# A change to a kernel

A Trainium2 kernel in Tile. Each change is traced through the code before it is run; then its result is given, and at the end why.

## The inputs

From the reference program:

~~~python
D_MODEL = 1024
BATCH = 1
SEQ = 256
DEPTH = 1
MOBA_HEAD_DIM = 64
MOBA_HEADS = (D_MODEL // 2) // MOBA_HEAD_DIM
MOBA_WIDTH = MOBA_HEADS * MOBA_HEAD_DIM
MOBA_BLOCK = 256
MOBA_TOPK = 3
Q_BLOCK = 128
GLA_HEADS = 4
GLA_VAL_DIM = (D_MODEL // 2) // GLA_HEADS
GLA_KEY_DIM = GLA_VAL_DIM // 2
GLA_VWIDTH = GLA_HEADS * GLA_VAL_DIM
GLA_KWIDTH = GLA_HEADS * GLA_KEY_DIM
GLA_GATE_RANK = 16
GLA_GATE_TAU = 16.0
GLA_CHUNK = 64
MIX_WIDTH = MOBA_WIDTH + GLA_VWIDTH
IN_COLS = 3 * MOBA_WIDTH + 2 * GLA_KWIDTH + 2 * GLA_VWIDTH + GLA_GATE_RANK
D_FF = 256 * ((8 * D_MODEL // 3 + 255) // 256)
CONV_WIDTH = 3
ROPE_THETA = 10000.0
EPS = 1e-6
MIX_WIDTH_2 = 256
CONV_K = 3
GMLP_GROUPS = 4
GMLP_CHUNK = 128
HEAD_DIM = 64
SB_HEADS = MIX_WIDTH_2 // HEAD_DIM
FOX_HEADS = MIX_WIDTH_2 // HEAD_DIM
N_BRANCH = 4
FFN_HIDDEN = -(-8 * D_MODEL // (3 * 256)) * 256
N_IN = sum(IN_SPLIT_SIZES)
_drawn_inputs = setup_inputs
def setup_inputs(seed=0):
    out = dict(first_inputs(seed))
    for name, value in second_inputs(seed + 1).items():
        if name != "x":
            out[name + "_2"] = value
    return out
def setup_inputs(seed=0):
    import zlib
    import numpy as np
    out = dict(_drawn_inputs(seed))
    spreads = {}
    factors = {'gla_norm_g': 4.744,
     'ffn_norm_g': 3.013,
     'conv_b': 3.082,
     'gmlp_ln_g_2': 5.066,
     'gmlp_ln_b_2': 22.05,
     'fox_q_norm_g_2': 7.994,
     'fox_k_norm_g_2': 8.0,
     'b_spatial_2': 2.783,
     'norm_ffn_g_2': 2.798}
    for name, (base, spread) in spreads.items():
        noise = np.random.default_rng([zlib.crc32(name.encode()), seed]).standard_normal(out[name].shape)
        drawn = base * np.exp(spread * noise) if base else spread * noise
        out[name] = __import__('jax').numpy.asarray(drawn.astype(out[name].dtype))
    for name, factor in factors.items():
        out[name] = (out[name] * factor).astype(out[name].dtype)
    return out
~~~

## The kernel

This version passes the check below. Parts that the changes do not touch are left out, as marked.

~~~python
from contextlib import ExitStack
import numpy as np
import concourse.bass as bass
import concourse.tile as tile
from concourse import mybir
from concourse._compat import with_exitstack
F32 = mybir.dt.float32
F32R = mybir.dt.float32r
BF = mybir.dt.bfloat16
I32 = mybir.dt.int32
AF = mybir.ActivationFunctionType
ALU = mybir.AluOpType
AX = mybir.AxisListType
PSUM = bass.MemoryType.PSUM
D, T, FF = 1024, 256, 2816
KD, KF = D // 128, FF // 128
EPS = 1e-6
NEG = -1.0e30
CHUNK = 64
AHEAD = 4
WARM = 14
LEVELS = (1, 2, 4, 8, 16, 32)
N_PIECES = 12 + 4 + 22 + 11 + 11 + 16 + 4 + 4 + 22 + 11
_SM = {}
_n = 0
for _name, _w in (("g_attn", 8), ("g_ffn", 8), ("g_fin", 8), ("g_mix", 8), ("g_ffn2", 8),
                  ("w_glr", 128), ("g_gla", 4), ("conv_w", 132), ("conv_b", 44), ("conv2", 6), ("ln_g", 256),
                  ("ln_b", 256), ("b_s", 256), ("fq_g", 1), ("fk_g", 1), ("f_b", 1),
                  ("w_s", 512), ("w_f", 32)):
    _SM[_name] = (_n, _w)
    _n += _w
SM_W = _n
SM_FIRST = 40
_CS = {}
# ... lines 35 to 39 left out
CS_W = _n
@with_exitstack
def block_kernel(ctx: ExitStack, tc: tile.TileContext, xT, wst, sm_d, cs_d, lv_d, gup_d, out, dbg=None):
    nc = tc.nc
    V, S, G, PE = nc.vector, nc.scalar, nc.gpsimd, nc.tensor
    dbg = dbg or {}
    def pool(name, bufs, **kw):
        return tc.tile_pool(name=name, bufs=bufs, reuse_waits="tile", **kw)
    const = ctx.enter_context(tc.tile_pool(name="const", bufs=1))
    raws = ctx.enter_context(tc.tile_pool(name="raws", bufs=3))
    parts = ctx.enter_context(tc.tile_pool(name="parts", bufs=5))
    resid = ctx.enter_context(tc.tile_pool(name="resid", bufs=1))
    mmp = ctx.enter_context(tc.tile_pool(name="mmp", bufs=4, space=PSUM))
    atp = ctx.enter_context(tc.tile_pool(name="atp", bufs=4, space=PSUM))
    def mm_tile():
        return mmp.tile([128, 512], F32, name="mm", tag="mm")
    def at_tile():
        return atp.tile([128, 512], F32, name="at", tag="at")
    def f32(ap):
        return ap.bitcast(F32)
    X = resid.tile([128, KD, T], F32, name="X")
    sm = const.tile([128, SM_W], F32, name="sm")
    cs = const.tile([128, CS_W], F32, name="cs")
    lv = const.tile([128, len(LEVELS), 64], I32, name="lv")
    gup = const.tile([17, 256], F32, name="gup")
    nc.scalar.dma_start(out=sm[:, :SM_FIRST], in_=sm_d[:, :SM_FIRST])
    def load_x(a, b):
        nc.sync.dma_start(out=X[:, a:b, :], in_=xT[:, a:b, :])
    def late_loads():
        nc.sync.dma_start(out=cs, in_=cs_d)
        nc.sync.dma_start(out=sm[:, SM_FIRST:], in_=sm_d[:, SM_FIRST:])
        nc.sync.dma_start(out=lv, in_=lv_d)
        nc.sync.dma_start(out=gup, in_=gup_d)
    def par(name):
        o, w = _SM[name]
        return sm[:, o:o + w]
    def cst(name):
        o, w = _CS[name]
        return cs[:, o:o + w]
    ident = cst("ident")
    ones = const.tile([128, 128], F32, name="ones")
    V.memset(ones, 1.0)
    warm = const.tile([128, 1], F32, name="warm")
# ... lines 83 to 86 left out
    nones = const.tile([128, 128], F32, name="nones")
    V.memset(nones, -1.0)
    class Stream:
        def __init__(self):
            self.loaded, self.split, self.used = 0, 0, 0
            self.raw, self.hl = {}, {}
        def load_to(self, n, first=False):
            while self.loaded < min(n, N_PIECES):
                i = self.loaded
                self.raw[i] = raws.tile([128, 2048], F32, name="raw", tag="raw")
                if first:
                    for c in (0, 512):
                        nc.sync.dma_start(out=self.raw[i][:, c:c + 512], in_=wst[i][:, c:c + 512])
# ... lines 100 to 105 left out
        def split_to(self, n):
            while self.split < min(n, 2 * N_PIECES):
                i, h = divmod(self.split, 2)
                self.load_to(i + 3)
                hi = parts.tile([128, 1024], F32R, name="hi", tag="hi")
                lo = parts.tile([128, 1024], F32R, name="lo", tag="lo")
# ... lines 112 to 118 left out
        def tiles(self, n=1):
            h, t = divmod(self.used, 8)
            assert t + n <= 8
            self.split_to(h + AHEAD)
            self.used += n
            self.hl.pop(h - 1, None)
            hi, lo = self.hl[h]
            return hi[:, t * 128:(t + n) * 128], lo[:, t * 128:(t + n) * 128]
    st = Stream()
    load_x(0, 1)
    st.load_to(1, first=True)
    st.load_to(2)
    late_loads()
    identb = const.tile([128, 128], BF, name="identb")
    V.tensor_copy(identb, ident)
    causalb = const.tile([128, 128], BF, name="causalb")
    V.tensor_copy(causalb, cst("causal"))
    def mm3(ps, lh, ll, rh, rl, start, stop, **kw):
        PE.matmul(ps, lh, rh, start=start, stop=False, **kw)
        PE.matmul(ps, lh, rl, start=False, stop=False, **kw)
        PE.matmul(ps, ll, rh, start=False, stop=stop, **kw)
    def fm(ps, xh, xl, ks, start=True, stop=True, **kw):
        ks = list(ks)
        for n, k in enumerate(ks):
            wh, wl = st.tiles()
            mm3(ps, wh, wl, xh[:, k, :], xl[:, k, :], start and n == 0, stop and n == len(ks) - 1, **kw)
    def fm_pair(ps, xh, xl):
        for n, (a, k) in enumerate([(a, k) for a in range(2) for k in range(KD - 1)] + [(0, KD - 1), (1, KD - 1)]):
            wh, wl = st.tiles()
            mm3(ps[:, a * T:(a + 1) * T], wh, wl, xh[:, k, :], xl[:, k, :], n == 0, k == KD - 1,
                skip_group_check=True)
    def tm(dests, xh, xl):
        ws = [st.tiles(2) for _ in range(KD)]
        for i, ps in enumerate(dests):
            t = slice(i * 128, (i + 1) * 128)
            for k, (wh, wl) in enumerate(ws):
                mm3(ps, xh[:, k, t], xl[:, k, t], wh, wl, k == 0, k == KD - 1)
    def split_from(h, l, src):
        S.copy(h, src)
        V.tensor_tensor(l, src, f32(h), op=ALU.subtract)
    def bcast(cols, n, width, wk):
        b = wk.tile([128, n, width], F32, name="bc", tag="bc", bufs=2)
        V.tensor_copy(b, cols[:, :, None].to_broadcast([128, n, width]))
        return b.rearrange("p n w -> p (n w)")
    def rstd_cols(ssq, n, scale, wk):
        v, r, t = (wk.tile([128, n], F32, name=m, tag=m, bufs=4) for m in ("rv", "rc", "rt"))
        V.tensor_scalar(v, ssq, scale, EPS, op0=ALU.mult, op1=ALU.add)
        S.activation(r, v, AF.Sqrt)
        V.reciprocal(r, r)
        V.tensor_tensor(t, r, r, op=ALU.mult)
        V.tensor_tensor(t, t, v, op=ALU.mult)
        V.tensor_scalar(t, t, -0.5, 1.5, op0=ALU.mult, op1=ALU.add)
        V.tensor_tensor(r, r, t, op=ALU.mult)
        return r
    def token_sums(rows):
        ps = at_tile()
        for i in range(2):
            PE.matmul(ps[:, i:i + 1], rows[:, i * 128:(i + 1) * 128], ones[:, 0:1], start=True, stop=True)
        return ps[:, 0:2]
    def spread(r, wk):
        pb = at_tile()
        for i in range(2):
            b = bcast(r[:, i:i + 1], 1, 128, wk)
            PE.matmul(pb[:, i * 128:(i + 1) * 128], b, ident, start=True, stop=True)
        rb = wk.tile([128, T], F32, name="rb", tag="rb", bufs=2)
        S.copy(rb, pb[:, :T])
        return rb
    class SumSq:
        def __init__(self, wk, tag):
            self.wk, self.n = wk, 0
            self.s = wk.tile([128, T], F32, name="ss" + tag, tag="ss" + tag, bufs=1)
        def add(self, src, scale=1.0):
            if self.n == 0:
                S.activation(self.s, src, AF.Square, scale=scale)
            else:
                q = self.wk.tile([128, T], F32, name="sq", tag="sq", bufs=3)
                S.activation(q, src, AF.Square, scale=scale)
                G.tensor_tensor(self.s, self.s, q, op=ALU.add)
            self.n += 1
    def scaled(k, g, xh, xl):
        S.activation(xh[:, k, :], X[:, k, :], AF.Identity, scale=g[:, k:k + 1])
        V.scalar_tensor_tensor(xl[:, k, :], X[:, k, :], g[:, k:k + 1], f32(xh[:, k, :]), op0=ALU.mult,
                               op1=ALU.subtract)
    def normed(rb, g, xh, xl, wk):
        for k in range(KD):
            t = wk.tile([128, T], F32, name="xt", tag="xt", bufs=3)
            V.tensor_tensor(t, X[:, k, :], rb, op=ALU.mult)
            S.activation(xh[:, k, :], t, AF.Identity, scale=g[:, k:k + 1])
            V.scalar_tensor_tensor(xl[:, k, :], t, g[:, k:k + 1], f32(xh[:, k, :]), op0=ALU.mult,
                                   op1=ALU.subtract)
    bigs = ctx.enter_context(tc.tile_pool(name="bigs", bufs=1))
    def new_x():
        return (bigs.tile([128, KD, T], F32R, name="xh", tag="xh"), bigs.tile([128, KD, T], F32R, name="xl", tag="xl"))
    def new_y():
        return (bigs.tile([128, KD, T], F32R, name="yh", tag="yh"), bigs.tile([128, KD, T], F32R, name="yl", tag="yl"))
    nwk = ctx.enter_context(tc.tile_pool(name="nwk", bufs=1))
    bg = []
    def pump(n=1):
        for _ in range(n):
            for g in list(bg):
                try:
                    next(g)
                    break
                except StopIteration:
                    bg.remove(g)
    def drain(*gs):
        for g in (gs or list(bg)):
            for _ in g:
                pass
            if g in bg:
                bg.remove(g)
    def log_sig(z, wk, tag, shape, n=2):
        a = wk.tile(shape, F32, name=tag, tag=tag, bufs=n)
        S.activation(a, z, AF.Abs)
        S.activation(a, a, AF.Exp, scale=-1.0)
        S.activation(a, a, AF.Ln, bias=1.0)
        return a
    def softmax_pv(scs, pts, scale, wk, vs_, done):
        Ps = []
        for hd in range(2):
            sc = scs[hd]
            mx = wk.tile([128, 2], F32, name="mx", tag="mx", bufs=4)
            V.tensor_reduce(mx[:, 0:1], sc[:, 0:128], axis=AX.X, op=ALU.max)
            V.tensor_reduce(mx[:, 1:2], sc[:, 128:384], axis=AX.X, op=ALU.max)
            V.tensor_scalar(mx, mx, -scale, None, op0=ALU.mult)
            P = wk.tile([128, 384], F32, name="P", tag="P", bufs=3)
            sums = wk.tile([128, 2], F32, name="sums", tag="sums", bufs=4)
            for i, c in ((0, slice(0, 128)), (1, slice(128, 384))):
                S.activation(P[:, c], sc[:, c], AF.Exp, bias=mx[:, i:i + 1], scale=scale, accum_out=sums[:, i:i + 1])
            V.reciprocal(sums, sums)
            for i, c in ((0, slice(0, 128)), (1, slice(128, 384))):
                if hd:
                    V.tensor_scalar(P[:, c], P[:, c], sums[:, i:i + 1], None, op0=ALU.mult)
                else:
                    S.activation(P[:, c], P[:, c], AF.Copy, scale=sums[:, i:i + 1])
            Ps.append(P)
            yield
        PTs = []
        for hd in range(2):
            for j in range(3):
                PE.transpose(pts[hd][:, j * 128:(j + 1) * 128], Ps[hd][:, j * 128:(j + 1) * 128], ident)
            PT = wk.tile([128, 384], F32, name="PT", tag="PT", bufs=3)
            S.copy(PT, pts[hd][:, 0:384])
            PTs.append(PT)
            yield
        po = pts[0]
        for hd in range(2):
            o = po[hd * 64:(hd + 1) * 64, :T]
            PE.matmul(o, vs_[hd][0], PTs[hd][:, 0:256], start=True, stop=False, skip_group_check=True)
            PE.matmul(o[:, 128:256], vs_[hd][1], PTs[hd][:, 256:384], start=False, stop=True, skip_group_check=True)
        yield
        done(po[:, :T])
        yield
    class Boundary:
        def __init__(self, g, sums=None):
            self.g = g
            self.h, self.l = new_y()
            self.ss = SumSq(nwk, "a")
            self.s2, self.g2 = (SumSq(nwk, "b"), sums) if sums is not None else (None, None)
        def add(self, d, ps):
            V.tensor_tensor(X[:, d, :], X[:, d, :], ps, op=ALU.add)
            scaled(d, self.g, self.h, self.l)
            self.ss.add(X[:, d, :])
            if self.s2 is not None:
                self.s2.add(X[:, d, :], scale=self.g2[:, d:d + 1])
        def finish(self):
            r = rstd_cols(token_sums(self.ss.s), 2, 1.0 / D, nwk)
            self.r1 = r
            if self.s2 is not None:
                rr = nwk.tile([128, 2], F32, name="rr")
                V.tensor_tensor(rr, r, r, op=ALU.mult)
                V.tensor_tensor(rr, rr, token_sums(self.s2.s), op=ALU.mult)
                r2 = rstd_cols(rr, 2, 1.0 / D, nwk)
                r = nwk.tile([128, 2], F32, name="r12")
                V.tensor_tensor(r, self.r1, r2, op=ALU.mult)
            self.r = r
            self.rb = spread(r, nwk)
        def normed(self):
            self.xh, self.xl = new_x()
            normed(self.rb, self.g, self.xh, self.xl, nwk)
    with pool("first", 1) as wk:
        ss = SumSq(nwk, "a")
        xh, xl = new_x()
        for k in range(KD):
            scaled(k, par("g_attn"), xh, xl)
            if k == 0:
                st.split_to(1)
        for k in range(KD):
            ss.add(X[:, k, :])
        gqk = wk.tile([128, 4, T], F32, name="gqk", tag="u4")
        gq, gk = gqk[:, 0:2], gqk[:, 2:4]
        pss = []
        for n in range(2):
            pss.append(mm_tile())
            if n == 0:
                fm_pair(pss[-1], xh, xl)
                r = rstd_cols(token_sums(ss.s), 2, 1.0 / D, nwk)
                rb = spread(r, nwk)
            else:
                for j in range(2):
                    fm(pss[-1][:, j * T:(j + 1) * T], xh, xl, range(KD))
        rbb = rb[:, None, :].to_broadcast([128, 2, T])
        V.scalar_tensor_tensor(gq, pss[0].rearrange("p (a t) -> p a t", a=2), 0.125, rbb, op0=ALU.mult, op1=ALU.mult)
        V.tensor_tensor(gk, pss[1].rearrange("p (a t) -> p a t", a=2), rbb, op=ALU.mult)
        yh, yl = new_y()
        cosr = wk.tile([128, T], F32, name="cosr")
        sinr = wk.tile([128, T], F32, name="sinr")
        V.tensor_tensor(cosr, cst("cos"), rb, op=ALU.mult)
        V.tensor_tensor(sinr, cst("sin"), rb, op=ALU.mult)
        wgh = wk.tile([128, 128], F32R, name="wgh")
        wgl = wk.tile([128, 128], F32R, name="wgl")
        split_from(wgh, wgl, par("w_glr"))
        pg = at_tile()
        for k in range(KD):
            mm3(pg[:16, :T], wgh[:, k * 16:(k + 1) * 16], wgl[:, k * 16:(k + 1) * 16], xh[:, k, :], xl[:, k, :],
                k == 0, k == KD - 1)
        glr = wk.tile([17, T], F32, name="glr")
        V.memset(glr, 1.0)
        V.tensor_tensor(glr[:16], pg[:16, :T], rb[:16], op=ALU.mult)
        AT = wk.tile([128, 2, 4, 128], F32, name="AT")
        OFF = wk.tile([128, 4, 128], F32, name="OFF")
        gv = wk.tile([128, 2, 512], F32, name="gv")
        sg = wk.tile([128, 4, T], F32, name="sg")
        Gc = wk.tile([128, 2, T], F32, name="Gc")
        def gla():
            la = wk.tile([128, 2, 256], F32, name="la", tag="E", bufs=2)
            pz = at_tile()
            for i in range(2):
                PE.matmul(pz[:, i * 256:(i + 1) * 256], glr[:, i * 128:(i + 1) * 128], gup, start=True, stop=True)
            pzv = pz.rearrange("p (i f) -> p i f", i=2)
            l1 = log_sig(pzv, wk, "Dl", [128, 2, 256])
            V.scalar_tensor_tensor(la, pzv, 0.0, l1, op0=ALU.min, op1=ALU.subtract)
            yield
            pG = at_tile()
            for a in range(2):
                for i in range(2):
                    PE.matmul(pG[:, a * 256 + i * 128:a * 256 + (i + 1) * 128], la[:, i, a * 128:(a + 1) * 128],
                              cst("tri16"), start=True, stop=True)
            S.copy(Gc.rearrange("p a t -> p (a t)"), pG)
            yield
            gf, qf, kf = (t.rearrange("p a t -> p (a t)") for t in (Gc, gq, gk))
            qk = wk.tile([128, 512], F32, name="qk", tag="Kl", bufs=2)
            V.tensor_tensor(qk, qf, kf, op=ALU.mult)
# ... lines 362 to 366 left out
            dg = wk.tile([128, 8], F32, name="dg")
# ... lines 368 to 371 left out
            Qb = [wk.tile([128, 2, 2, 2, 64], F32, name=f"Qb{n}") for n in range(2)]
            for q_ in Qb:
                G.memset(q_, 0.0)
            for n, h in enumerate(LEVELS):
                Dl = wk.tile([128, 512], F32, name="Dl", tag="Dl", bufs=2)
# ... lines 377 to 381 left out
                E = wk.tile([128, 512], F32, name="E", tag="E", bufs=2)
                S.activation(E, Dl, AF.Exp)
                Kl = wk.tile([128, 512], F32, name="Kl", tag="Kl", bufs=2)
                G.tensor_tensor(Kl, kf, E, op=ALU.mult)
                qv, ev = (t.rearrange("p (x n two h) -> p x n two h", x=4, two=2, h=h) for t in (qf, E))
                Q = Qb[n % 2]
# ... lines 388 to 396 left out
                        PE.matmul(pmv[:, i, a, :], Kl[:, a * 256 + i * 128:a * 256 + (i + 1) * 128],
                                  Q[:, a, i].rearrange("p e u -> p (e u)"), start=True, stop=True)
                yield
                o = AT.rearrange("p i e (n two h) -> p (i e) n two h", two=2, h=h)[:, :, :, 1, :]
                V.copy_predicated(o, lv[:, n, None, :].to_broadcast([128, 8, 64]).rearrange(
                    "p e (n h) -> p e n h", h=h), pm.rearrange("p (e n h) -> p e n h", e=8, h=h))
                yield
            gc = Gc.rearrange("p a (i c t) -> p (a i) c t", i=2, c=2)
            last = gc[:, :, 0, 63:64]
            Dl = wk.tile([128, 512], F32, name="Dl", tag="Dl", bufs=2)
            dc = Dl.rearrange("p (x c t) -> p x c t", c=2, t=64)
            V.tensor_tensor(dc[:, :, 0, :], last.to_broadcast([128, 4, 64]), gc[:, :, 0, :], op=ALU.subtract)
            V.tensor_copy(dc[:, :, 1, :], gc[:, :, 1, :])
            E = wk.tile([128, 512], F32, name="E", tag="E", bufs=2)
            S.activation(E, Dl, AF.Exp)
            ec = E.rearrange("p (x c t) -> p x c t", c=2, t=64)
            kc, qc = (t.rearrange("p a (i c t) -> p (a i) c t", i=2, c=2) for t in (gk, gq))
            Kl = wk.tile([128, 512], F32, name="Kl", tag="Kl", bufs=2)
            kl = Kl.rearrange("p (x t) -> p x t", t=128)[:, :, :64]
            V.tensor_tensor(kl, kc[:, :, 0, :], ec[:, :, 0, :], op=ALU.mult)
            Q = Qb[0]
            for hd in range(2):
                rows = slice(hd * 64, (hd + 1) * 64)
                V.tensor_tensor(Q[rows, :, :, hd, :].rearrange("p a i t -> p (a i) t"), qc[rows, :, 1, :],
                                ec[rows, :, 1, :], op=ALU.mult)
            yield
            pm = at_tile()
            pmv = pm.rearrange("p (i a u) -> p i a u", i=2, a=2)
            for i in range(2):
                for a in range(2):
                    PE.matmul(pmv[:64, i, a, :], kl[:, a * 2 + i, :], Q[:, a, i].rearrange("p e u -> p (e u)"),
                              start=True, stop=True)
            yield
            S.copy(AT.rearrange("p i e t -> p (i e) t")[:64, :, 64:], pm[:64].rearrange("p (e u) -> p e u", e=8))
            ga = Gc.rearrange("p a (c t) -> p a c t", c=4)
            lasts = ga[:, :, :, 63:64]
            l01 = wk.tile([128, 2, 1], F32, name="l01")
            V.tensor_tensor(l01, lasts[:, :, 0, :], lasts[:, :, 1, :], op=ALU.add)
            Dl = wk.tile([128, 512], F32, name="Dl", tag="Dl", bufs=2)
            d4 = Dl.rearrange("p (a c t) -> p a c t", a=2, c=4)
            V.tensor_tensor(d4[:, :, 0, :], l01.to_broadcast([128, 2, 64]), ga[:, :, 0, :], op=ALU.subtract)
            V.tensor_tensor(d4[:, :, 1, :], lasts[:, :, 1, :].to_broadcast([128, 2, 64]), ga[:, :, 1, :],
                            op=ALU.subtract)
            V.tensor_copy(d4[:, :, 2, :], ga[:, :, 2, :])
            V.tensor_tensor(d4[:, :, 3, :], lasts[:, :, 2, :].to_broadcast([128, 2, 64]), ga[:, :, 3, :], op=ALU.add)
            E = wk.tile([128, 512], F32, name="E", tag="E", bufs=2)
            S.activation(E, Dl, AF.Exp)
            e2 = E.rearrange("p (a t) -> p a t", a=2)
            Kl = wk.tile([128, 512], F32, name="Kl", tag="Kl", bufs=2)
            k2 = Kl.rearrange("p (a t) -> p a t", a=2)[:, :, :128]
            V.tensor_tensor(k2, gk[:, :, :128], e2[:, :, :128], op=ALU.mult)
            Q2 = wk.tile([128, 2, 2, 128], F32, name="Q2")
            G.memset(Q2, 0.0)
            for hd in range(2):
                rows = slice(hd * 64, (hd + 1) * 64)
                V.tensor_tensor(Q2[rows, :, hd, :], gq[rows, :, 128:], e2[rows, :, 128:], op=ALU.mult)
            yield
            pm = at_tile()
            for a in range(2):
                PE.matmul(pm[:, a * 256:(a + 1) * 256], k2[:, a, :], Q2[:, a].rearrange("p e t -> p (e t)"),
                          start=True, stop=True)
            S.copy(OFF.rearrange("p e t -> p (e t)"), pm)
            yield
        def gla_out():
            oT = wk.tile([128, 4, T], F32, name="oT", tag="u4")
            ssq = at_tile()
            for e2_ in range(2):
                po = at_tile()
                for e in (2 * e2_, 2 * e2_ + 1):
                    o = po[:, (e % 2) * 256:(e % 2 + 1) * 256]
                    v = slice(e * 128, (e + 1) * 128)
                    PE.matmul(o[:, :128], gv[:, 0, v], AT[:, 0, e, :], start=True, stop=True)
                    PE.matmul(o[:, 128:], gv[:, 0, v], OFF[:, e, :], start=True, stop=False)
                    PE.matmul(o[:, 128:], gv[:, 1, v], AT[:, 1, e, :], start=False, stop=True)
                yield
                dst = oT[:, 2 * e2_:2 * e2_ + 2, :].rearrange("p e t -> p (e t)")
                S.copy(dst, po)
                sq = wk.tile([128, 512], F32, name="osq", tag="E", bufs=2)
                S.activation(sq, po, AF.Square)
                yield
                for e in (2 * e2_, 2 * e2_ + 1):
                    for i in range(2):
                        PE.matmul(ssq[:, e * 2 + i:e * 2 + i + 1],
                                  sq[:, (e % 2) * 256 + i * 128:(e % 2) * 256 + (i + 1) * 128], ones[:, 0:1],
                                  start=True, stop=True)
                yield
            r = rstd_cols(ssq[:, :8], 8, 1.0 / 128, wk)
            S.activation(sg, sg, AF.Silu)
            for e2_ in range(2):
                pb = at_tile()
                for n in range(4):
                    c = e2_ * 4 + n
                    b = bcast(r[:, c:c + 1], 1, 128, wk)
                    PE.matmul(pb[:, n * 128:(n + 1) * 128], b, ident, start=True, stop=True)
                yield
                o = oT[:, 2 * e2_:2 * e2_ + 2, :].rearrange("p e t -> p (e t)")
                V.tensor_tensor(o, o, pb, op=ALU.mult)
                for e in (2 * e2_, 2 * e2_ + 1):
                    V.scalar_tensor_tensor(oT[:, e, :], oT[:, e, :], par("g_gla")[:, e:e + 1], sg[:, e, :],
                                           op0=ALU.mult, op1=ALU.mult)
                    split_from(yh[:, 4 + e, :], yl[:, 4 + e, :], oT[:, e, :])
                yield
        qb = wk.tile([128, 4, 2, T], F32, name="qb")
        kT = wk.tile([128, 4, T], F32, name="kT")
        mv = wk.tile([128, 2, 512], F32, name="mv")
        def rotary(ps, a, is_q):
            p, b, c = (wk.tile([128, T], F32, name=n, tag=n, bufs=2) for n in ("rop", "rob", "roc"))
            S.copy(p, ps[:, :T])
            for o, i in ((0, 64), (64, 0)):
                V.tensor_tensor(b[o:o + 64, :], p[i:i + 64, :], sinr[i:i + 64, :], op=ALU.mult)
            G.tensor_tensor(c, p, cosr, op=ALU.mult)
            if is_q:
                G.tensor_tensor(c, c, b, op=ALU.add)
                for hd in range(2):
                    S.activation(qb[:, a, hd, :], c, AF.Copy, scale=cst("rhead")[:, hd:hd + 1])
            else:
                G.tensor_tensor(kT[:, a, :], c, b, op=ALU.add)
        def moba(a):
            pss = []
            for hd in range(2):
                ps = at_tile()
                for i, c, n in ((0, 0, 128), (1, 128, 256)):
                    PE.matmul(ps[:, c:c + n], qb[:, a, hd, i * 128:(i + 1) * 128], kT[:, a, :n],
                              start=True, stop=False, skip_group_check=True)
                    PE.matmul(ps[:, c + n - 128:c + n], identb, causalb, start=False, stop=True,
                              skip_group_check=True)
                pss.append(ps)
            yield
            vs_ = []
            for hd in range(2):
                v = slice((2 * a + hd) * 64, (2 * a + hd + 1) * 64)
                vs_.append((mv[:, 0, v], mv[:, 1, v]))
            yield from softmax_pv(pss, pss, 0.125, wk, vs_, lambda p: split_from(yh[:, a, :], yl[:, a, :], p))
        def values_into(dst):
            for c in range(2):
                ps = mm_tile()
                tm([ps[:, :256], ps[:, 256:]], xh, xl)
                for i in range(2):
                    S.activation(dst[:, i, c * 256:(c + 1) * 256], ps[:, i * 256:(i + 1) * 256], AF.Copy,
                                 scale=r[:, i:i + 1])
                pump(4)
        g_gla = gla()
        bg.append(g_gla)
        values_into(mv)
        g_moba = [moba(a) for a in range(4)]
        for a in range(4):
            for is_q in (True, False):
                ps = mm_tile()
                fm(ps[:, :T], xh, xl, range(KD))
                rotary(ps, a, is_q)
                pump(2)
            bg.append(g_moba[a])
        values_into(gv)
        drain(g_gla)
        g_go = gla_out()
        bg.append(g_go)
        for e in range(4):
            ps = mm_tile()
            fm(ps[:, :T], xh, xl, range(KD))
            V.tensor_tensor(sg[:, e, :], ps[:, :T], rb, op=ALU.mult)
            pump(3)
        drain(*g_moba)
        if "ya" in dbg:
            drain(g_go)
            for k in range(KD):
                t = wk.tile([128, T], F32, name="dbgt")
                V.tensor_tensor(t, f32(yh[:, k, :]), f32(yl[:, k, :]), op=ALU.add)
                nc.sync.dma_start(out=dbg["ya"][:, k, :], in_=t)
        accs = [mm_tile() for _ in range(4)]
        for half in range(2):
            for d in range(KD):
                a = accs[d // 2]
                fm(a[:, (d % 2) * T:(d % 2 + 1) * T], yh, yl, range(4 * half, 4 * half + 4),
                   start=(half == 0 and d % 2 == 0), stop=(half == 1), skip_group_check=True)
                if half and d % 2:
                    if d == 1:
                        nb_ = Boundary(par("g_ffn"))
                    for e in (d - 1, d):
                        nb_.add(e, a[:, (e % 2) * T:(e % 2 + 1) * T])
                pump(2)
            drain(g_go)
    if "x1" in dbg:
        nc.sync.dma_start(out=dbg["x1"], in_=X)
    def gated_ffn(nb, emit, finish):
        with pool("ffn", 1) as wk:
            hh = wk.tile([128, KF, T], F32R, name="hh")
            hl = wk.tile([128, KF, T], F32R, name="hl")
            held = []
            def hidden(ps, j):
                split_from(hh[:, j, :], hl[:, j, :], emit(ps, j, wk))
            for j in range(KF):
                ps = mm_tile()
                if j == 0:
                    fm_pair(ps, nb.h, nb.l)
                    nb.finish()
                    nb.normed()
                else:
                    x = (nb.h, nb.l) if j < 2 else (nb.xh, nb.xl)
                    for half in range(2):
                        fm(ps[:, half * T:(half + 1) * T], *x, range(KD))
                if j < 2:
                    t = wk.tile([128, 2, T], F32, name="held", tag="held", bufs=2)
                    V.tensor_tensor(t, ps.rearrange("p (a t) -> p a t", a=2),
                                    nb.rb[:, None, :].to_broadcast([128, 2, T]), op=ALU.mult)
                    hidden(t.rearrange("p a t -> p (a t)"), j)
                else:
                    hidden(ps, j)
            for d in range(KD):
                ps = mm_tile()
                fm(ps[:, :T], hh, hl, range(KF))
                finish(d, ps[:, :T], wk)
    def conv_emit(ps, j, wk):
        w = par("conv_w").rearrange("p (j t) -> p j t", t=3)
        b = par("conv_b")
        c = []
        for half in range(2):
            n = half * KF + j
            p = ps[:, half * T:(half + 1) * T]
            t = wk.tile([128, T], F32, name="cv", tag="cv", bufs=4)
            S.activation(t, p, AF.Identity, bias=b[:, n:n + 1], scale=w[:, n, 2:3])
            V.scalar_tensor_tensor(t[:, 1:], p[:, :T - 1], w[:, n, 1:2], t[:, 1:], op0=ALU.mult, op1=ALU.add)
            V.scalar_tensor_tensor(t[:, 2:], p[:, :T - 2], w[:, n, 0:1], t[:, 2:], op0=ALU.mult, op1=ALU.add)
            c.append(t)
        S.activation(c[0], c[0], AF.Silu)
        V.tensor_tensor(c[0], c[0], c[1], op=ALU.mult)
        return c[0]
    ggm = const.tile([128, KD], F32, name="ggm")
    V.tensor_tensor(ggm, par("g_fin"), par("g_mix"), op=ALU.mult)
    holder = []
    def first_end(d, ps, wk):
        if not holder:
            holder.append(Boundary(ggm, par("g_fin")))
        holder[0].add(d, ps)
    gated_ffn(nb_, conv_emit, first_end)
    nb_ = holder[0]
    with pool("second", 1) as wk:
        yh, yl = new_x()
        fr = [wk.tile([128, 2, T], F32, name="fr", tag="t2", bufs=4) for _ in range(2)]
        pss = []
        for n in range(2):
            pss.append(mm_tile())
            if n == 0:
                fm_pair(pss[-1], nb_.h, nb_.l)
                nb_.finish()
            else:
                for j in range(2):
                    fm(pss[-1][:, j * T:(j + 1) * T], nb_.h, nb_.l, range(KD))
        for n, ps in enumerate(pss):
            V.tensor_tensor(fr[n], ps.rearrange("p (a t) -> p a t", a=2),
                            nb_.rb[:, None, :].to_broadcast([128, 2, T]), op=ALU.mult)
        xh, xl, rb, r = nb_.h, nb_.l, nb_.rb, nb_.r
        rbb = rb[:, None, :].to_broadcast([128, 2, T])
        rsq = wk.tile([128, T], F32, name="rsq")
        V.tensor_tensor(rsq, rb, rb, op=ALU.mult)
        ws = wk.tile([128, 4, 128], F32, name="ws")
        G.affine_select(out=ws, in_=par("w_s").rearrange("p (g t) -> p g t", g=4), pattern=[[0, 4], [1, 128]],
                        compare_op=ALU.is_ge, fill=0.0, base=0, channel_multiplier=-1)
        wfh = wk.tile([128, 32], F32R, name="wfh")
        wfl = wk.tile([128, 32], F32R, name="wfl")
        split_from(wfh, wfl, par("w_f"))
        pf = at_tile()
        for k in range(KD):
            mm3(pf[:4, :T], wfh[:, k * 4:(k + 1) * 4], wfl[:, k * 4:(k + 1) * 4], xh[:, k, :], xl[:, k, :],
                k == 0, k == KD - 1)
        zf = wk.tile([4, T], F32, name="zf")
        V.tensor_tensor(zf, pf[:4, :T], rb[:4], op=ALU.mult)
        V.tensor_scalar(zf, zf, par("f_b")[:4], None, op0=ALU.add)
        l1 = log_sig(zf, wk, "lzf", [4, T], 1)
        V.scalar_tensor_tensor(zf, zf, 0.0, l1, op0=ALU.min, op1=ALU.subtract)
# ... lines 666 to 668 left out
        lf = wk.tile([128, 2, 4], F32, name="lf")
        V.tensor_copy(lf.rearrange("p i h -> p (i h)"), pl[:, :8])
        lfb = wk.tile([128, 2, 4, 128], F32, name="lfb")
# ... lines 672 to 677 left out
        Fq = wk.tile([128, 8], F32, name="Fq")
        V.tensor_copy(Fq, pF[:, :8])
        def proj():
            ps = mm_tile()
            for j in range(2):
                fm(ps[:, j * T:(j + 1) * T], xh, xl, range(KD))
                pump(2)
            return ps.rearrange("p (c t) -> p c t", c=2)
        q4 = wk.tile([128, 2, 2, 2, T], F32, name="q4", tag="u8a")
        G.memset(q4, 0.0)
        qf, qs = q4[:, 0], q4[:, 1]
        kv4 = wk.tile([128, 4, 2, T], F32, name="kv4", tag="u8b")
        kfx, ks, vfx, vs = (kv4[:, n] for n in range(4))
        def head_norm(src, g, dst, scale, bd):
            sq = wk.tile([128, 512], F32, name="hsq", tag="hsq", bufs=1)
# ... lines 693 to 707 left out
            gs = wk.tile([128, 1], F32, name="gs", tag="gs", bufs=2)
# ... lines 709 to 717 left out
        def fox(a):
            pss, lgs, vs_ = [], [], []
            for hd in range(2):
                e = 2 * a + hd
                ps = at_tile()
                for i, c, n in ((0, 0, 128), (1, 128, 256)):
# ... lines 724 to 732 left out
                    PE.matmul(ps[:, c + n - 128:c + n], identb, causalb, start=False, stop=True,
                              skip_group_check=True)
                pss.append(ps)
                yield
                lg = wk.tile([128, 384], F32, name="lg", tag="lg", bufs=2)
                V.tensor_scalar(lg[:, :128], ps[:, :128], Fq[:, e:e + 1], None, op0=ALU.add)
                V.tensor_scalar(lg[:, 128:], ps[:, 128:384], Fq[:, 4 + e:5 + e], None, op0=ALU.add)
                lgs.append(lg)
                v = slice(e * 64, (e + 1) * 64)
                vs_.append((vfx[:, 0, v], vfx[:, 1, v]))
                yield
            yield from softmax_pv(lgs, pss, 1.0, wk, vs_, lambda p: split_from(yh[:, 6 + a, :], yl[:, 6 + a, :], p))
        def stick(a):
            strict = cst("strict")[:, None, :].to_broadcast([128, 2, 128])
            if True:
# ... lines 748 to 751 left out
                w0 = wk.tile([128, 2, 256], F32, name="w0", tag="w0", bufs=1)
                w1 = wk.tile([128, 2, 128], F32, name="w1", tag="w1", bufs=1)
                n0 = wk.tile([128, 2, 256], F32, name="n0", tag="n0", bufs=1)
                n1 = wk.tile([128, 2, 128], F32, name="n1", tag="n1", bufs=1)
# ... lines 756 to 783 left out
                yield
                split_from(yh[:, 4 + a, :], yl[:, 4 + a, :], po[:, :T])
                yield
        def spatial(u, vt):
            ln_g, ln_b = par("ln_g"), par("ln_b")
            S.activation(vt, vt, AF.Gelu_apprx_tanh)
            S.activation(u, u, AF.Gelu_apprx_tanh)
            yield
            mv_ = wk.tile([128, 2, 2], F32, name="mv_")
            for i in range(2):
                bn = wk.tile([128, 6], F32, name="bn", tag="bn", bufs=2)
# ... lines 795 to 803 left out
            yield
            bs = par("b_s").rearrange("p (c t) -> p c t", c=2)
            for c in range(2):
                pm = at_tile()
# ... lines 808 to 813 left out
                t = wk.tile([128, 2, 128], F32, name="mx2", tag="mx2", bufs=2)
# ... lines 815 to 817 left out
                V.tensor_tensor(tf, tf, u[:, c, :], op=ALU.mult)
                split_from(yh[:, 2 + c, :], yl[:, 2 + c, :], tf)
                yield
        bg.append(head_norm(fr[0], par("fq_g"), qf, 0.125, True))
        bg.append(head_norm(fr[1], par("fk_g"), kfx, 1.0, False))
        def values(dst):
            ps = mm_tile()
            tm([ps[:, :256], ps[:, 256:]], xh, xl)
            for i in range(2):
                S.activation(dst[:, i, :], ps[:, i * 256:(i + 1) * 256], AF.Copy, scale=r[:, i:i + 1])
            pump(4)
        values(vfx)
        bg.extend([fox(0), fox(1)])
        ps = proj()
        for hd in range(2):
# ... lines 833 to 835 left out
        V.tensor_tensor(ks, ps, rbb, op=ALU.mult)
        values(vs)
        bg.extend([stick(0), stick(1)])
        w3 = par("conv2").rearrange("p (c t) -> p c t", t=3)
        ps = proj()
        cc = wk.tile([128, 2, T], F32, name="cc", tag="t2", bufs=4)
        V.tensor_tensor(cc, ps, rsq[:, None, :].to_broadcast([128, 2, T]), op=ALU.mult)
        ps = proj()
        V.tensor_tensor(cc, cc, ps, op=ALU.mult)
        cy = wk.tile([128, 2, T], F32, name="cy", tag="t2", bufs=4)
# ... lines 846 to 852 left out
        V.tensor_tensor(cy, cy, ps, op=ALU.mult)
        split_from(yh[:, 0:2, :], yl[:, 0:2, :], cy)
        vt = wk.tile([128, 2, T], F32, name="vt", tag="t2", bufs=4)
        values(vt)
        ps = proj()
        u = wk.tile([128, 2, T], F32, name="u", tag="t2", bufs=4)
        V.tensor_tensor(u, ps, rbb, op=ALU.mult)
        bg.append(spatial(u, vt))
        rb1 = spread(nb_.r1, nwk)
        for k in range(KD):
            V.scalar_tensor_tensor(X[:, k, :], X[:, k, :], par("g_fin")[:, k:k + 1], rb1, op0=ALU.mult, op1=ALU.mult)
        if "x2" in dbg:
            nc.sync.dma_start(out=dbg["x2"], in_=X)
        mh = wk.tile([128, KD, T], F32R, name="mh", tag="u8a")
        ml = wk.tile([128, KD, T], F32R, name="ml", tag="u8b")
        gates = {}
        def gate(d):
            gates[d] = wk.tile([128, 4, T], F32, name="gate", tag="gate", bufs=4)
            for n2 in range(2):
                ps = proj()
                g = gates[d][:, 2 * n2:2 * n2 + 2, :]
                V.tensor_tensor(g, ps, rbb, op=ALU.mult)
        def branch(d):
            g = gates.pop(d)
            S.activation(g, g, AF.Sigmoid)
            for n2 in range(2):
                ps = mm_tile()
                for n in (2 * n2, 2 * n2 + 1):
                    fm(ps[:, (n % 2) * T:(n % 2 + 1) * T], yh, yl, (2 * n, 2 * n + 1))
                t = g[:, 2 * n2:2 * n2 + 2, :]
                V.tensor_tensor(t, t, ps.rearrange("p (c t) -> p c t", c=2), op=ALU.mult)
            V.tensor_tensor(g[:, 0:2, :], g[:, 0:2, :], g[:, 2:4, :], op=ALU.add)
            V.tensor_tensor(g[:, 0, :], g[:, 0, :], g[:, 1, :], op=ALU.add)
            split_from(mh[:, d, :], ml[:, d, :], g[:, 0, :])
        LAG = 3
        for d in range(LAG):
            gate(d)
        drain()
        if "yb" in dbg:
            for k in range(KD):
                t = wk.tile([128, T], F32, name="dbgt")
                V.tensor_tensor(t, f32(yh[:, k, :]), f32(yl[:, k, :]), op=ALU.add)
                nc.sync.dma_start(out=dbg["yb"][:, k, :], in_=t)
        for d in range(KD):
# ... lines 897 to 899 left out
        for d in range(KD):
            ps = mm_tile()
            fm(ps[:, :T], mh, ml, range(KD))
            if d == 0:
                nb_ = Boundary(par("g_ffn2"))
            nb_.add(d, ps[:, :T])
    if "x3" in dbg:
        nc.sync.dma_start(out=dbg["x3"], in_=X)
    def swiglu_emit(ps, j, wk):
        t = wk.tile([128, T], F32, name="cv", tag="cv", bufs=4)
        S.activation(t, ps[:, :T], AF.Silu)
        V.tensor_tensor(t, t, ps[:, T:], op=ALU.mult)
        return t
    def second_end(d, ps, wk):
        V.tensor_tensor(X[:, d, :], X[:, d, :], ps, op=ALU.add)
        nc.sync.dma_start(out=out[:, d, :], in_=X[:, d, :])
    gated_ffn(nb_, swiglu_emit, second_end)
    assert st.used == 16 * N_PIECES, st.used
def _constants():
    c = np.zeros((128, CS_W), np.float32)
    def put(name, a):
        o, w = _CS[name]
        c[:, o:o + w] = a
# ... lines 923 to 943 left out
def _tiles(w):
    k, n = w.shape
    return w.reshape(k // 128, 128, n // 128, 128).transpose(2, 0, 1, 3)
def _pieces(t):
    t = t.reshape(-1, 16, 128, 128)
    return t.transpose(0, 2, 1, 3).reshape(-1, 128, 2048)
def _first(t):
    t = t.reshape(-1, 8, 128, 128)
    a, b = t[0], t[1]
    return np.concatenate([a[:7], b[:7], a[7:], b[7:], t[2:].reshape(-1, 128, 128)])
def _halves(t):
    return t.reshape(8, 8, 128, 2, 2, 32).transpose(0, 1, 2, 4, 3, 5)
def _tokens(w):
    k, n = w.shape
    return w.reshape(k // 128, 128, n // 256, 256).transpose(2, 1, 0, 3).reshape(-1, 128, 2048)
def _rows(v):
    return v.reshape(-1, 128).T
def _layout(i):
    i = {k: np.asarray(v) for k, v in i.items()}
    sm = np.zeros((128, SM_W), np.float32)
    def put(name, a):
        o, w = _SM[name]
        sm[:, o:o + w] = a
    w = i["w_in"][0]
    w2 = i["w_in_2"][0]
    put("g_attn", _rows(i["attn_norm_g"][0]))
    put("g_ffn", _rows(i["ffn_norm_g"][0]))
    put("g_fin", _rows(i["final_norm_g"]))
    put("g_mix", _rows(i["norm_mix_g_2"][0]))
    put("g_ffn2", _rows(i["norm_ffn_g_2"][0]))
    put("g_gla", i["gla_norm_g"][0].T)
    put("conv_w", i["conv_w"][0].reshape(3, 44, 128).transpose(2, 1, 0).reshape(128, 132))
    put("conv_b", _rows(i["conv_b"][0]))
# ... lines 977 to 981 left out
    put("fq_g", np.tile(i["fox_q_norm_g_2"][0], 2)[:, None])
    put("fk_g", np.tile(i["fox_k_norm_g_2"][0], 2)[:, None])
# ... lines 984 to 987 left out
    def cols(m, a, n):
        return m[:, a:a + n]
    up, fin = i["w_ffn_up"][0], i["w_ffn_in_2"][0]
    def paired(m):
        t = _tiles(m).reshape(2, KF, KD, 128, 128)
        return t.transpose(1, 0, 2, 3, 4)
# ... lines 994 to 1002 left out
    for d in range(lag):
        seq.append(g[d])
    for d in range(8):
        if d + lag < 8:
            seq.append(g[d + lag])
        seq.append(b[d])
    parts = [
        _pieces(_first(_tiles(cols(w, 1536, 512)))),
# ... lines 1011 to 1036 left out
def kernel(**inputs):
    import concourse.bacc as _bacc
    from concourse.bass_utils import run_bass_kernel_spmd as _run
    arrays = _layout(inputs)
    nc = _bacc.Bacc("TRN2", target_bir_lowering=False, num_devices=1)
    args = [nc.dram_tensor(n, a.shape, mybir.dt.from_np(a.dtype), kind="ExternalInput").ap() for n, a in arrays.items()]
    o = nc.dram_tensor("out", (128, KD, T), F32, kind="ExternalOutput").ap()
    with tile.TileContext(nc) as tc:
        block_kernel(tc, *args, o)
    r = _run(nc, [arrays], core_ids=[0])
    got = np.asarray(r.results[0]["out"])
    return np.ascontiguousarray(got.transpose(1, 0, 2).reshape(D, T).T)[None]
~~~

## The check

Each version is built for the chip and then run in the instruction-level simulator with its race detector on. The run must end, and the outputs must be finite and agree with the reference within bounds. A version can fail by a data race, a semaphore race, a deadlock, NaN or inf, wrong values, a read of memory that it has not written, or a refusal by the build. The simulator fills memory that was never written with NaN and refuses most reads of bytes that still belong to an earlier tile. Tile gives a tile its slot at its first write; tiles of one tag take their slots in the order in which the code first writes them, while other ready work may be reordered; a deadlock over slots is found when the kernel is built.

## Change 1, to the kernel above

~~~diff
--- before.py
+++ after.py
@@ -270,9 +270,9 @@
         done(po[:, :T])
         yield
     class Boundary:
-        def __init__(self, g, sums=None):
-            self.g = g
-            self.h, self.l = new_y()
+        def __init__(self, g, sums=None, first=None, then=None):
+            self.g, self.then = g, then or new_x
+            self.h, self.l = (first or new_y)()
             self.ss = SumSq(nwk, "a")
             self.s2, self.g2 = (SumSq(nwk, "b"), sums) if sums is not None else (None, None)
         def add(self, d, ps):
@@ -294,7 +294,7 @@
             self.r = r
             self.rb = spread(r, nwk)
         def normed(self):
-            self.xh, self.xl = new_x()
+            self.xh, self.xl = self.then()
             normed(self.rb, self.g, self.xh, self.xl, nwk)
     with pool("first", 1) as wk:
         ss = SumSq(nwk, "a")
@@ -458,7 +458,6 @@
             S.copy(OFF.rearrange("p e t -> p (e t)"), pm)
             yield
         def gla_out():
-            oT = wk.tile([128, 4, T], F32, name="oT", tag="u4")
             ssq = at_tile()
             for e2_ in range(2):
                 po = at_tile()
@@ -481,7 +480,6 @@
                                   start=True, stop=True)
                 yield
             r = rstd_cols(ssq[:, :8], 8, 1.0 / 128, wk)
-            S.activation(sg, sg, AF.Silu)
             for e2_ in range(2):
                 pb = at_tile()
                 for n in range(4):
@@ -491,10 +489,13 @@
                 yield
                 o = oT[:, 2 * e2_:2 * e2_ + 2, :].rearrange("p e t -> p (e t)")
                 V.tensor_tensor(o, o, pb, op=ALU.mult)
-                for e in (2 * e2_, 2 * e2_ + 1):
-                    V.scalar_tensor_tensor(oT[:, e, :], oT[:, e, :], par("g_gla")[:, e:e + 1], sg[:, e, :],
-                                           op0=ALU.mult, op1=ALU.mult)
-                    split_from(yh[:, 4 + e, :], yl[:, 4 + e, :], oT[:, e, :])
+                yield
+        def gla_gated():
+            S.activation(sg, sg, AF.Silu)
+            for e in range(4):
+                V.scalar_tensor_tensor(oT[:, e, :], oT[:, e, :], par("g_gla")[:, e:e + 1], sg[:, e, :],
+                                       op0=ALU.mult, op1=ALU.mult)
+                split_from(yh[:, 4 + e, :], yl[:, 4 + e, :], oT[:, e, :])
                 yield
         qb = wk.tile([128, 4, 2, T], F32, name="qb")
         kT = wk.tile([128, 4, T], F32, name="kT")
@@ -548,13 +549,17 @@
             bg.append(g_moba[a])
         values_into(gv)
         drain(g_gla)
+        oT = wk.tile([128, 4, T], F32, name="oT", tag="u4")
         g_go = gla_out()
-        bg.append(g_go)
+        bg.insert(0, g_go)
         for e in range(4):
             ps = mm_tile()
             fm(ps[:, :T], xh, xl, range(KD))
             V.tensor_tensor(sg[:, e, :], ps[:, :T], rb, op=ALU.mult)
             pump(3)
+        drain(g_go)
+        g_go = gla_gated()
+        bg.insert(0, g_go)
         drain(*g_moba)
         if "ya" in dbg:
             drain(g_go)
@@ -570,7 +575,7 @@
                    start=(half == 0 and d % 2 == 0), stop=(half == 1), skip_group_check=True)
                 if half and d % 2:
                     if d == 1:
-                        nb_ = Boundary(par("g_ffn"))
+                        nb_ = Boundary(par("g_ffn"), first=new_x, then=new_y)
                     for e in (d - 1, d):
                         nb_.add(e, a[:, (e % 2) * T:(e % 2 + 1) * T])
                 pump(2)
~~~

### Trace

1. The hunks.
- `Boundary.__init__` takes `first` and `then`; `self.h, self.l` come from `first or new_y`. This touches tags `xh`, `xl`, `yh`, `yl` of pool `bigs` (bufs=1, each [128, 8, 256] F32R).
- `Boundary.normed` allocates from `self.then()` instead of `new_x()`.
- `oT` (tag `u4`, pool `first`, one slot shared with `gqk`) is no longer allocated inside `gla_out`.
- `S.activation(sg, sg, AF.Silu)` leaves `gla_out`.
- The gating and `split_from(yh[:, 4 + e, :], ...)` move to a new generator `gla_gated`, with one yield per e.
- `oT` is allocated after `drain(g_gla)`; `g_go` goes to the front of `bg`; after the `sg` loop come `drain(g_go)` and `gla_gated()` at the front of `bg`. This alters the order in which tag `at` (4 PSUM slots) is taken.
- The first `Boundary` writes `h, l` into the x tags and `xh, xl` into the y tags.

2. Is `oT` bound before use? `gla_out` is a generator and its body first runs at `pump(3)`, after `oT = wk.tile(...)` in the enclosing function. The first write is `S.copy(dst, po)`. The `u4` slot needs `gqk` released. The readers of `gq` and `gk` are in `gla`, and `drain(g_gla)` traces all of them earlier. Part of `gla` is left out, but the drain covers those lines too. No reader of `gqk` follows the first write of `oT`.

3. Is `sg` written before the Silu? The loop writes `sg[:, e, :]` for e = 0 to 3, and `gla_gated` is created after that loop. The Silu runs once per generator, on all four rows. `oT` rows 0:2 and 2:4 are written by `S.copy(dst, po)` and scaled by `pb` inside `gla_out`, and `drain(g_go)` finishes it first. The arithmetic per element is unchanged: `oT * pb`, then `* g_gla * silu(sg)`.

4. Are `yh[:, 4:8]` written before the second half reads them? `gla_gated` has four yields. `drain(*g_moba)` advances only the moba generators and removes them from `bg`. In half 0, `pump(2)` at d = 0 traces the Silu, e = 0 and e = 1; at d = 1 it traces e = 2 and e = 3. Half 0 reads `range(0, 4)`, written by moba and drained before. `drain(g_go)` at the end of half 0 precedes `range(4, 8)`. Every row has its writer first.

5. How far has moba come when `gla_out` is put in front? `pump` advances only the first live generator of `bg`. Before the `sg` loop the pumps are 2 × 4 = 8 in `values_into(mv)`, 8 × 2 = 16 in the rotary loop and 8 in `values_into(gv)`, 32 in all. The printed part of `gla` has 2 + 6 × 2 + 2 + 2 = 18 yields, and left-out lines may add more. A moba has 1 + 2 + 2 + 1 + 1 = 7 yields. With 18 yields, `gla` ends at pump 18, inside trip a = 2 (pumps 17 to 20). Moba 0 was appended after pump 12. The other 14 pumps take moba 0 and moba 1 exactly to their last yields, with `done` traced. With extra yields in the left-out lines, one moba may be suspended part-way. At most one is, since only the front generator advances.

6. Does the `at` tag run out while one moba is suspended? A suspended moba holds at most `pss[0]` and `pss[1]`, two slots, and their remaining readers are traced only after `gla_out`. `gla_out` takes tiles in this order:
- `po` (e2_ = 0) is first written by its matmuls.
- `ssq` is first written after that.
- `po` (e2_ = 1) is then written. The first `po` has had its readers `S.copy(dst, po)` and the Square traced already.
- `pb` (0) comes after `rstd_cols(ssq[:, :8], ...)`, whose `V.tensor_scalar(v, ssq, ...)` is the last read of `ssq`.
- `pb` (1) comes after `V.tensor_tensor(o, o, pb, ...)` of trip 0.

At every first write, at most one other `gla_out` tile has readers still untraced, so two slots are enough, and 2 + 2 = 4. A strictly rotating slot choice would put a new tile behind a suspended moba tile. The Trainium skill (Tile) speaks of slot allocation from the free pool, without saying which free slot is taken. In the printed count no moba is suspended part-way, so the question arises only through unseen yields.

7. Do the SBUF tags of `wk` clash? `gla_out` uses `E` (bufs=2), `bc` and `rv`, `rc`, `rt`. Moba uses `mx`, `P`, `sums` and `PT`. The sets are disjoint, so a suspended moba blocks none of them. `gla_out` has 2 × 3 + 2 × 2 = 10 yields. The `sg` loop pumps 12, so `gla_out` ends at pump 10 in trip e = 3 and the last two pumps go to the mobas, which `drain(*g_moba)` completes.

8. Can the first `Boundary` get its slots? At half 1, d = 1, `new_x()` makes tiles of tags `xh` and `xl`, first written by `scaled(0, ...)`. The earlier `xh, xl` must be released. Their last reader is `fm(ps[:, :T], xh, xl, range(KD))` in the `sg` loop at e = 3, traced long before. The name `xh` is not read again in pool `first`. The four `accs` hold all four `mm` slots, and `fm` for d = 2 to 7 keeps reading `yh, yl`, which are still live and undisturbed. `nb_.add` for d = 1, 3, 5, 7 needs only X, the x tags and the `nwk` tags `ssa` and `sq`. The earlier `ssa` tile was last read by `token_sums(ss.s)`. No cycle forms here.

9. Can `normed` get the y tags? In `gated_ffn`, j = 0 runs `fm_pair(ps, nb.h, nb.l)`, `finish` and then `normed`, which writes `new_y()` tiles. The old `yh, yl` were last read by `fm` at half 1, d = 7. j = 1 reads `nb.h, nb.l` in the x tags; j = 2 to 21 read `nb.xh, nb.xl` in the y tags. The two pairs are live together in different tags, each fully written for k = 0 to 7 before its reads. The values match the old ones: `h, l` are scaled by g and then by `rb` in `held`, and `xh, xl` are normed.

10. Do the later boundaries still fit? `Boundary(ggm, par("g_fin"))` uses the defaults, so `h, l` come from `new_y()` at d = 0 of the down projection. The y slot now holds the first `nb.xh`, last read at j = 21. The down loop reads `hh, hl` only. In pool `second`, `yh, yl = new_x()` needs the first `nb.h, nb.l`, last read at j = 1. `Boundary(ggm, par("g_fin"))` never calls `normed`. The third `Boundary(par("g_ffn2"))` takes `new_y()` after the gates' projections. Lines 897 to 899 are left out and unchanged, and the tile in that slot is the same second-boundary `h, l` as before. Its `then` falls back to `new_x` through `then or new_x`.

11. Engines and space. The Silu on ScalarE moves next to the `S.copy` calls of `split_from` and the weight stream. The Trainium skill (ScalarE: Activation LUTs) says the compiler puts a table load before each activation that needs one. Operands, dtypes and shapes are unchanged, and no tag is added or enlarged. The weight tiles from `st.tiles` are taken in the same sequence, since no `fm` or `tm` moves. No explicit semaphore is touched, and Tile orders the tile accesses.

12. Weighing. No fault is certain on the printed lines. The riskiest new write is `scaled` into the reused `xh` slot, closed by the last old read standing in the `sg` loop. Next is the early `gla_out` on tag `at`, closed by the count of at most 2 + 2 live tiles. The remaining risk is a slot deadlock at build if unseen yields leave a moba suspended. The forecast is a pass.

Verdict before the run: it passes the check (chance of passing: 85 in 100).

### Result

The version passed the check.

## Why change 1 passed

A near version read memory that it had not written, or went out of bounds:

~~~text
RuntimeError: Attempt to read data for sbuf tensor sg_370 (id: 63) accessed memory that's partially uninitialized
~~~

From that version to this one (the hunks that bear on the fault; 4 others are left out):

~~~diff
--- before.py
+++ after.py
@@ -482,5 +481,4 @@
                 yield
             r = rstd_cols(ssq[:, :8], 8, 1.0 / 128, wk)
-            S.activation(sg, sg, AF.Silu)
             for e2_ in range(2):
                 pb = at_tile()
@@ -492,8 +490,11 @@
                 o = oT[:, 2 * e2_:2 * e2_ + 2, :].rearrange("p e t -> p (e t)")
                 V.tensor_tensor(o, o, pb, op=ALU.mult)
-                for e in (2 * e2_, 2 * e2_ + 1):
-                    V.scalar_tensor_tensor(oT[:, e, :], oT[:, e, :], par("g_gla")[:, e:e + 1], sg[:, e, :],
-                                           op0=ALU.mult, op1=ALU.mult)
-                    split_from(yh[:, 4 + e, :], yl[:, 4 + e, :], oT[:, e, :])
+                yield
+        def gla_gated():
+            S.activation(sg, sg, AF.Silu)
+            for e in range(4):
+                V.scalar_tensor_tensor(oT[:, e, :], oT[:, e, :], par("g_gla")[:, e:e + 1], sg[:, e, :],
+                                       op0=ALU.mult, op1=ALU.mult)
+                split_from(yh[:, 4 + e, :], yl[:, 4 + e, :], oT[:, e, :])
                 yield
         qb = wk.tile([128, 4, 2, T], F32, name="qb")
@@ -549,4 +550,5 @@
         values_into(gv)
         drain(g_gla)
+        oT = wk.tile([128, 4, T], F32, name="oT", tag="u4")
         g_go = gla_out()
         bg.insert(0, g_go)
@@ -556,4 +558,7 @@
             V.tensor_tensor(sg[:, e, :], ps[:, :T], rb, op=ALU.mult)
             pump(3)
+        drain(g_go)
+        g_go = gla_gated()
+        bg.insert(0, g_go)
         drain(*g_moba)
         if "ya" in dbg:
~~~

The exposed place is the read of `sg`. `pump` advances only the first live generator, so `bg.insert(0, g_go)` gives `gla_out` the pumps of the loop that writes `sg[:, e, :]`, one row and `pump(3)` per trip. The deciding rule comes from the code and the message: the order of `next` calls is the program order, and a read traced before its writer finds unwritten bytes.

The near version already has that `bg.insert(0, g_go)`, with `S.activation(sg, sg, AF.Silu)` still inside `gla_out`, after 2 × 3 = 6 yields. Pump 7, the first of trip e = 2, traces it. Rows 0 to 2 are then written and row 3 is not. That fits "sg_370 ... partially uninitialized". The message names no instruction, but the Silu is the only read of `sg` traced ahead of a row's writer: the gating reads rows 0 and 1 at pump 8, and rows 2 and 3 at pump 10, after row 3 is written.

In the original kernel `bg.append(g_go)` protected the same line. The 32 earlier pumps, less at least 18 for `gla`, leave at least 14 of the 28 moba yields ahead of `gla_out`, more than the loop's 12 pumps.

Here the Silu and the gating stand in `gla_gated`, and `g_go = gla_gated()` follows both the loop and `drain(g_go)`. All four rows of `sg` and the scaled `oT` have their writers traced first. A chip run of either version: not run.

The trace in hindsight. Step 3 decided it: `gla_gated` is created after the loop that writes `sg[:, e, :]`. Step 12 left this read out of its ranking, although the near run failed on `sg`. The counts hold: 32 pumps, 18 printed yields in `gla`, 7 per moba, 10 in `gla_out` against 12 pumps.

Steps 2, 5 and 6 rested on left-out lines of `gla`, step 10 on left-out lines of pool `second`, and step 11's remark on the weight stream on the left-out part of `split_to`. The result settles the doubt of steps 6 and 12: the build found no slot deadlock on tag `at`. Whether a moba was suspended part-way stays open.

To carry over. When a change moves a background generator forward in a queue that the main loop advances step by step, count its yields against the loop's trips. For each tile it reads, check that every row's writer is traced before that read.
